# A change to a kernel

A Trainium2 kernel in raw Bass for eight cores. Each change is traced through the code before it is run; then its result is given, and at the end why.

## The inputs

From the reference program:

~~~python
D_MODEL = 1024
BATCH = 1
SEQ = 1024
DEPTH = 1
GRID_W = 64
CTX_LEN = 256
N_MLA_HEADS = 8
MLA_Q_RANK = 256
MLA_KV_RANK = 128
MLA_NOPE_DIM = 64
MLA_ROPE_DIM = 32
MLA_QK_DIM = MLA_NOPE_DIM + MLA_ROPE_DIM
MLA_V_DIM = 64
N_GLA_HEADS = 4
GLA_DK = 64
GLA_DV = 128
GLA_GATE_RANK = 16
GLA_GATE_NORM = 16.0
GLA_CHUNK = 64
D_FF = 2816
MACARON_WEIGHT = 0.5
Q_BLOCK = 128
ROPE_BASE = 10000.0
EPS = 1e-6
N_MOD = 9
D_MLA_OUT = N_MLA_HEADS * MLA_V_DIM
D_GLA_OUT = N_GLA_HEADS * GLA_DV
D_MIX = D_MLA_OUT + D_GLA_OUT
IN_SPLITS = (MLA_Q_RANK, MLA_KV_RANK + MLA_ROPE_DIM, N_GLA_HEADS * GLA_DK, N_GLA_HEADS * GLA_DK,
             D_GLA_OUT, D_GLA_OUT, 2 * GLA_GATE_RANK)
D_IN = 256 + 160 + 256 + 256 + 512 + 512 + 32
kernel_name = "hybrid_mla_gla_macaron_dit_block"
_drawn_inputs = setup_inputs
def setup_inputs(seed: int = 0) -> dict:
    key = jax.random.key(seed)
    ks = jax.random.split(key, 24)
    f32 = jnp.float32
    nrm = lambda k, shape, s: jax.random.normal(k, shape, f32) * s
    L, D = DEPTH, D_MODEL
    return {
        "x": nrm(ks[0], (BATCH, SEQ, D), 1.0),
        "c": nrm(ks[1], (BATCH, D), 1.0),
        "ctx": nrm(ks[2], (BATCH, CTX_LEN, D), 1.0),
        "c_ctx": nrm(ks[3], (D,), 1.0),
        "w_ada": nrm(ks[4], (L, D, N_MOD * D), 0.5 * D ** -0.5),
        "b_ada": nrm(ks[5], (L, N_MOD * D), 0.02),
        "norm_pre": 1.0 + nrm(ks[6], (L, 3, D), 0.05),
        "norm_post": 1.0 + nrm(ks[7], (L, 3, D), 0.05),
        "ffn1_w_in": nrm(ks[8], (L, D, 2 * D_FF), D ** -0.5),
        "ffn1_w_out": nrm(ks[9], (L, D_FF, D), D_FF ** -0.5),
        "ffn2_w_in": nrm(ks[10], (L, D, 2 * D_FF), D ** -0.5),
        "ffn2_w_out": nrm(ks[11], (L, D_FF, D), D_FF ** -0.5),
        "w_in": nrm(ks[12], (L, D, D_IN), D ** -0.5),
        "mla_q_norm": 1.0 + nrm(ks[13], (L, MLA_Q_RANK), 0.05),
        "mla_w_qb": nrm(ks[14], (L, MLA_Q_RANK, N_MLA_HEADS * MLA_QK_DIM), MLA_Q_RANK ** -0.5),
        "mla_kv_norm": 1.0 + nrm(ks[15], (L, MLA_KV_RANK), 0.05),
        "mla_w_kvb": nrm(ks[16], (L, MLA_KV_RANK, N_MLA_HEADS * (MLA_NOPE_DIM + MLA_V_DIM)), MLA_KV_RANK ** -0.5),
        "gla_w_a_fwd": nrm(ks[17], (L, GLA_GATE_RANK, N_GLA_HEADS * GLA_DK), GLA_GATE_RANK ** -0.5),
        "gla_b_a_fwd": nrm(ks[18], (L, N_GLA_HEADS * GLA_DK), 0.1),
        "gla_w_a_bwd": nrm(ks[19], (L, GLA_GATE_RANK, N_GLA_HEADS * GLA_DK), GLA_GATE_RANK ** -0.5),
        "gla_b_a_bwd": nrm(ks[20], (L, N_GLA_HEADS * GLA_DK), 0.1),
        "gla_norm": 1.0 + nrm(ks[21], (L, GLA_DV), 0.05),
        "w_out": nrm(ks[22], (L, D_MIX, D), D_MIX ** -0.5),
    }
def setup_inputs(seed=0):
    import zlib
    import numpy as np
    out = dict(_drawn_inputs(seed))
    spreads = {}
    factors = {'norm_post': 2.913,
     'mla_q_norm': 8.0,
     'mla_kv_norm': 8.0,
     'gla_b_a_fwd': 6.474,
     'gla_b_a_bwd': 6.363,
     'gla_norm': 20.797}
    for name, (base, spread) in spreads.items():
        noise = np.random.default_rng([zlib.crc32(name.encode()), seed]).standard_normal(out[name].shape)
        drawn = base * np.exp(spread * noise) if base else spread * noise
        out[name] = __import__('jax').numpy.asarray(drawn.astype(out[name].dtype))
    for name, factor in factors.items():
        out[name] = (out[name] * factor).astype(out[name].dtype)
    return out
~~~

## The kernel

This version passes the check below. Parts that the changes do not touch are left out, as marked.

~~~python
from contextlib import ExitStack
import numpy as np
import concourse.bass as bass
from concourse import mybir
CORES = 8
P = 128
D = 1024
DK = D // P
LAT = 1024
CTX = 256
TOK = LAT + CTX
FF = 2816
FJ = FF // P
HEADS, NOPE, ROPE, VD = 8, 64, 32, 64
QK = NOPE + ROPE
QRANK, KVRANK = 256, 128
GH, GDK, GDV, GRANK = 4, 64, 128, 16
GATES = GH * GDK
# ... lines 19 to 21 left out
BANK = 512
# ... lines 23 to 31 left out
CHUNKS = [(0, 512, 0), (512, 512, 0), (1024, 256, 1)]
# ... lines 33 to 36 left out
def split3(pe, acc, w, x, start, stop):
    pe.matmul(acc, w[0], x[0], start=start, stop=False)
    pe.matmul(acc, w[0], x[1], start=False, stop=False)
    return pe.matmul(acc, w[1], x[0], start=False, stop=stop)
def flat(ap):
    return ap.rearrange("p a b -> p (a b)")
def build(nc, x_t, cond, cond_cols, w_shift, w_ada, b_ada, pre, post, f1_in, f1_out, f2_in, f2_out, w_ks, w_tm, w_ow,
          rope_wa, consts_d, mask_d, gnorm_d, w_qb, w_kvb, w_out, out):
    with ExitStack() as ctx:
        def sem(name):
            return ctx.enter_context(nc.semaphore(name))
# ... lines 48 to 50 left out
        def put(name, shape, dt, at=None):
            size = int(np.prod(shape[1:])) * (1 if dt == U8 else 4)
            at = plan["at"] if at is None else at
            t = nc.alloc_sbuf_tensor_at(name, list(shape), dt, offset=at)
            plan["at"] = at + -(-size // 32) * 32
            assert plan["at"] <= end, (name, plan["at"] - end)
            return t
        bank = ctx.enter_context(nc.psum_tensor("bank", [P, 8, BANK], F32))
        ones = put("ones", [P, P], F32)
# ... lines 60 to 75 left out
        def kb(n):
            return arena + n * 1024
# ... lines 78 to 113 left out
        a_hi = [put(f"a_hi{c}", [P, DK, w], F32R, at=kb((40, 72, 104)[c])) for c, (_, w, _) in enumerate(CHUNKS)]
        a_lo = [put(f"a_lo{c}", [P, DK, w], F32R, at=kb((56, 88, 112)[c])) for c, (_, w, _) in enumerate(CHUNKS)]
# ... lines 116 to 118 left out
        UW = BANK + CTX
# ... lines 120 to 130 left out
        own = put("own", [P, D], F32, at=kb(4))
# ... lines 132 to 145 left out
        tm_raw = put("tm_raw", [P, DK, 3 * GATES], F32, at=kb(120))
        tm_lo = put("tm_lo", [P, DK, 3 * GATES], F32R, at=kb(120))
        assert plan["at"] == kb(144)
        ks_hi = put("ks_hi", [P, DK, 2 * P], F32R, at=kb(172))
# ... lines 150 to 159 stand in the diff
        kv_ring = put("kv_ring", [P, 4, 3 * GATES], F32, at=kb(177))
        zo = put("zo", [P, 4, P], F32, at=kb(153))
        cum = put("cum", [P, 4, P], F32)
# ... lines 163 to 321 left out
            dve.wait_ge(gains_done, 1)
        class Norms:
            def __init__(self, n, room, steps, post_s, pre_s):
# ... lines 325 to 345 stand in the diff
            kind, c = q.steps[n]
            if kind == "post":
# ... lines 348 to 359 stand in the diff
            link(act, "act", act.activation(r, bank[:, norm_bank(q, n), 0:w], ACT.Ln, bias=eps[:, :], scale=1.0 / D))
            act.activation(r, r, ACT.Exp, scale=-0.5).then_inc(q.rooted, 1)
        def norm_high(act, q, c, k):
            _, w, which = CHUNKS[c]
            if k == 0:
                act.wait_ge(gains_done, q.pre_s + 2)
            act.wait_ge(q.scaled, q.steps.index(("pre", c)) * DK + k + 1)
            act.activation(a_hi[c][:, k], q.room.tmp[:, k % 2, 0:w], ACT.Identity,
                           bias=mods[:, 3 * q.pre_s, k, which:which + 1]).then_inc(q.hi, 1)
        def norm_scale(dve, q, n, k):
            kind, c = q.steps[n]
            _, w, which = CHUNKS[c]
            if k == 0:
                dve.wait_ge(q.rooted, n + 1)
# ... lines 374 to 395 left out
        n2 = Norms("n2", room1, [(kind, c) for c in (0, 2, 1) for kind in ("post", "pre")], 0, 1)
        NCH, N2_STEPS = len(CHUNKS), len(n2.steps)
        H = FJ
# ... lines 399 to 410 left out
        s_comb, s_hi_s, s_lo_s, p_mm, p1_s, u_s, silu_s, uo_s, uh_s, ul_s = (
            sem(n) for n in ("s_comb", "s_hi", "s_lo", "p_mm", "p1", "u_add", "silu", "u_done", "u_high", "u_low"))
        u_out = [sem(f"u_out{i}") for i in range(5)]
        def adds_before(n):
            return NU * (n - 1)
# ... lines 416 to 425 left out
        def x_load(sp, q):
# ... lines 427 to 429 left out
            t0 = 0 if q == 0 else BANK
# ... lines 431 to 436 left out
        def n1_split(q, k):
            if q == 1:
                return bc_hi[:, k], bc_lo[:, k]
            hi, lo = (((b_hi[0], b_lo[0]), (b_hi[1], b_lo[1])) if q == 0 else
# ... lines 441 to 459 left out
        def n1_rooted(act, q):
            act.wait_ge(n1_stat, DK * (q + 1))
            r = n1_rstd(q)
            link(act, "act", act.activation(r, n1_bank(q), ACT.Ln, bias=eps[:, :], scale=1.0 / D))
            act.activation(r, r, ACT.Exp, scale=-0.5).then_inc(n1_root, 1)
# ... lines 465 to 474 left out
        def n1_low(dve, q, k):
            dve.wait_ge(b_hi_s, DK * q + k + 1)
            c = int(q == 1)
            hi, lo = n1_split(q, k)
# ... lines 479 to 509 left out
        def w1_load(sp, n):
            pair, half = divmod(n, 2)
            if n == 1:
                sp.wait_ge(n1_stat, DK * 3)
            if n >= 2:
                sp.wait_ge(s_lo_s, entry(n - 1, 0))
            for i in range(2):
                sp.dma_start(w1_raw[:, n % 2, i], f1_in[2 * (2 * pair + i) + half]).then_inc(w1_in[n % 2], 16)
# ... lines 518 to 533 left out
        def s_high(act, n, e):
            g = entry(n, e)
            if n == 0 or S_AT[e] is None:
                act.wait_ge(w1_in[n % 2], 32 * (n // 2 + 1))
            else:
                act.wait_ge(s_comb, 4 * (n - 1) + S_AT[e] + 1)
            if g >= RING:
                entry_read(act, g - RING)
            act.activation(s_hi[g % RING][:, :, :], s_source(n, e), ACT.Copy).then_inc(s_hi_s, 1)
        def s_low(dve, n, e):
            g = entry(n, e)
            dve.wait_ge(s_hi_s, g + 1)
            dve.tensor_tensor(s_lo[g % RING][:, :, :], s_source(n, e), s_hi[g % RING][:, :, :].bitcast(F32), ALU.subtract)\
                .then_inc(s_lo_s, 1)
# ... lines 548 to 561 left out
        def product(pe, n, i):
# ... lines 563 to 573 left out
            hi, lo = s_of(n, i)
# ... lines 575 to 577 left out
        def context_product(pe, n, tile):
# ... lines 579 to 588 left out
            for k in range(DK):
                hi, lo = s_of(n, (((0, 1), (7, 6)) if n else ((0, 1), (2, 3)))[tile][k // 4])
# ... lines 591 to 636 left out
        def first_scalar(act):
# ... lines 638 to 675 left out
            for n in range(1, H):
# ... lines 677 to 679 left out
                if n > 1:
                    s_high(act, n, 3)
# ... lines 682 to 694 stand in the diff
                    s_high(act, n + 1, 0)
                    s_high(act, n + 1, 1)
# ... lines 697 to 700 left out
                if n + 1 < H:
                    s_high(act, n + 1, 2)
                if value:
                    silu(n, 2, 6)
                    silu(n, 3, 7)
# ... lines 706 to 713 stand in the diff
                dve.tensor_tensor(out, a, bank[:, b], ALU.add).then_inc(u_s, 1)
            def place(n, b, own):
                if n % 2:
                    return own[:, :]
                rows_out(dve, b, n // 2)
                return v_block(b)
            def times(n, b, own, adds):
                if n % 2 == 0:
                    return
                dve.wait_ge(u_s, adds_before(n) + adds)
                dve.wait_ge(silu_s, 5 if n == 1 else 5 * (n // 2) + b + 1)
                dve.tensor_tensor(v_block(b), v_block(b), own[:, :], ALU.mult).then_inc(uo_s, 1)
# ... lines 726 to 780 left out
            for n in range(1, H):
                value = n % 2 == 0
                def unit(i):
                    if (n, i) in UNIT_AT:
                        ada_unit(dve, UNIT_AT[n, i])
# ... lines 786 to 830 stand in the diff
                def unit_load(i):
                    if (n, i) in UNIT_AT and UNIT_AT[n, i] + 1 < len(UNITS):
                        ada_load(sp, UNIT_AT[n, i] + 1)
                if not gate:
                    u_store(sp, n - 1, 3)
                unit_load(0)
# ... lines 837 to 844 stand in the diff
                if n == H - 1:
                    for s in range(4):
# ... lines 847 to 860 left out
        Y_A = [(0, mh, j) for mh in range(2) for j in range(FJ)]
# ... lines 862 to 864 left out
        U_LOADS = 2 * len(Y_STEPS) // 4
# ... lines 866 to 884 left out
        def u_load(sp, s):
# ... lines 886 to 899 left out
            t0, w = (0, UW) if c == 0 else (UW, BANK)
            for dst, src in ((u_hi, u_h), (u_lo, u_l)):
                sp.dma_start(dst[s % 4][:, 0:w].bitcast(F32), src[j, :, t0:t0 + w]).then_inc(u_in[s % 4], 16)
        def y_high(act, s):
            act.wait_ge(w2_in[s % 4], 16 * (W2_BEFORE + s // 4 + 1))
            if s >= 4:
                y_read(act, s - 4)
            elif s == 0:
                act.wait_ge(s_lo_s, entry(H, 0))
            act.activation(w2_hi[:, s % 4], w2_raw[:, s % 4], ACT.Copy).then_inc(y_w_hi, 1)
        def y_low(dve, s):
            dve.wait_ge(y_w_hi, s + 1)
            if s < 4:
                entry_read(dve, entry(H - 1, 3 + s // 2))
            dve.tensor_tensor(w2_lo[:, s % 4], w2_raw[:, s % 4], w2_hi[:, s % 4].bitcast(F32), ALU.subtract)\
                .then_inc(y_w_lo, 1)
        def y_product(pe, s):
# ... lines 917 to 927 stand in the diff
                    if j == 0:
                        claim(pe, ("y", c, m))
                    last = split3(pe, bank[:, y_bank(c, m), 0:x.stop - x.start],
                                  (w2_hi[:, s % 4, i * P:(i + 1) * P], w2_lo[:, s % 4, i * P:(i + 1) * P]),
                                  (u_hi[s % 4][:, x], u_lo[s % 4][:, x]), j == 0, j == FJ - 1)
                    if j == FJ - 1:
                        last.then_inc(b_full(("y", c, m)), 1)
            if j < FJ - 1:
                last.then_inc(y_mm, 1)
# ... lines 937 to 939 left out
        def many(kind, *n):
            return [(kind, i) for i in n]
        def mixed():
            after = {s: [] for s in range(len(Y_STEPS))}
            def at(s, *items):
                after[s].extend(items)
            B = len(Y_A)
            at(8, ("ksl", 0), ("x", 0))
            at(12, ("x", 2))
            at(21, *(("ev", (c, m)) for m in range(4) for c in (0, 2)))
            at(43, *(("ev", (c, m)) for m in range(4, DK) for c in (0, 2)))
            at(B + 2, ("x", 1))
# ... lines 952 to 971 stand in the diff
            for s in range(len(Y_STEPS)):
                if s + 2 < len(Y_STEPS):
# ... lines 974 to 993 stand in the diff
        RAW, OW_SLOTS = 4, 4
        MIX = mixed()
# ... lines 996 to 1012 left out
        turns, had = {}, [0] * 8
        def turn(name, b):
            turns[name] = b, had[b]
            had[b] += 1
        six = 0
        for kind, i in MIX + STEPS:
            if kind == "y":
                _, mh, j = Y_STEPS[i]
                if j == 0:
                    for m in range(4 * mh, 4 * mh + 4):
                        for c, _ in y_chunks(i):
                            turn((kind, c, m), y_bank(c, m))
# ... lines 1025 to 1033 stand in the diff
            elif kind == "lv":
                turn(("lv", i, 0), 4)
                turn(("lv", i, 1), 5)
# ... lines 1037 to 1043 left out
        for kind, i in STEPS:
# ... lines 1045 to 1047 left out
        bank_full = [sem(f"bank_full{b}") for b in range(8)]
# ... lines 1049 to 1051 left out
        def claim(pe, name):
            b, n = turns[name]
            if n:
                pe.wait_ge(bank_free[b], n)
            return bank[:, b]
        def full(eng, name):
            b, n = turns[name]
            eng.wait_ge(bank_full[b], n + 1)
            return bank[:, b]
        def claim_norm(pe, n):
            pe.wait_ge(bank_free[6 + n], 2)
        def freed(eng, name):
            b, n = turns[name]
            eng.wait_ge(bank_free[b], n + 1)
        def b_full(name):
# ... lines 1067 to 1072 stand in the diff
                pe.wait_ge(wide_free[g], n)
            else:
                for b in range(3 * g, 3 * g + 3):
# ... lines 1076 to 1089 left out
        tm_in = [*((u_in[i], U_LOADS) for i in range(4)), (sem("tm_in4"), 0)]
        wq_in, wkv_in, mask_in, rope_in, gnorm_in = (sem(f"{n}_in") for n in ("wq", "wkv", "mask", "rope", "gnorm"))
        ow_hi_s, ks_lo_s, ow_lo_s, ow_mm, tm_hi_s, tm_lo_s, ga_out, own_ones, own_out, qa_scaled, gate_out = (
            sem(n) for n in ("ow_hi", "ks_lo_s", "ow_lo_s", "ow_mm", "tm_hi_s", "tm_lo_s", "ga_out", "own_ones", "own_out",
                             "qa_scaled", "gate_out"))
# ... lines 1095 to 1109 left out
        KS_LOADS, LOADS = 4, 20
# ... lines 1111 to 1119 left out
        def stat(name, n=0, width=1):
# ... lines 1121 to 1152 left out
        def raw_load(sp, l):
            if l == 0:
                sp.wait_ge(p_mm, steps_before(H))
# ... lines 1156 to 1166 stand in the diff
                t0, w, _ = CHUNKS[c]
                sp.dma_start(xin[c][:, :, :], x_t[:, :, t0:t0 + w]).then_inc(x_again[c][0], 16)
            for kind, i in MIX:
# ... lines 1170 to 1173 left out
                    xin_load(i)
                if kind == "ksl":
                    for l in range(KS_LOADS):
# ... lines 1177 to 1187 stand in the diff
                sp.wait_ge(tm_hi_s, k - TM_IN + 1)
                tm_load(k)
            full(sp, ("side", 1))
# ... lines 1191 to 1226 left out
        def second_tensor(pe):
            def h(i):
                acc = claim(pe, ("h", i))
                pe.wait_ge(n2.rooted, 2)
# ... lines 1231 to 1249 stand in the diff
                pe.wait_ge(ow_lo_s, r + 1)
                last = split3(pe, acc, (a_hi[0][:, k, 0:P], a_lo[0][:, k, 0:P]),
                              split_of(KS_LOADS + r)[0:2], k == 0, k == DK - 1)
                last.then_inc(ow_mm if k < DK - 1 else b_full(name), 1)
            def gT(_):
# ... lines 1255 to 1258 left out
                last.then_inc(b_full(("gT", 0)), 1)
            def kT(_):
# ... lines 1261 to 1265 left out
            def zo_(_):
# ... lines 1267 to 1344 left out
            def kvs(c):
                t0, w, _ = CHUNKS[c]
# ... lines 1347 to 1413 left out
            def row(i):
                pe.wait_ge(gains_done, 4)
                col = (gain_post[:, 1], gain_pre[:, 2], mods[:, 6], gain_post[:, 2])[i]
                for half in range(2):
# ... lines 1418 to 1421 left out
                    last.then_inc(b_full(("row", i, half)), 1)
# ... lines 1423 to 1426 left out
            def mT(_):
                acc = flat(wide_claim(pe, ("mT", 0)))
                for name in (("pv", HEADS - 1), ("pv", HEADS - 2), ("o", 0)):
                    freed(pe, name)
# ... lines 1431 to 1438 stand in the diff
                do.get(kind, skip)(i)
            assert wide % 2 == 0
            pe.wait_ge(wide_free[0], wide // 2)
# ... lines 1442 to 1497 left out
        def second_scalar(act):
            def copy(dst, src):
                return act.activation(dst, src, ACT.Copy)
            def root(name, width):
# ... lines 1502 to 1507 left out
            def h(i):
                if i == 0:
                    act.wait_ge(n2.scaled, 2 * DK)
                    full(act, ("h", 1))
                src = full(act, ("h", i))
# ... lines 1513 to 1524 stand in the diff
                act.wait_ge(own_out, 1)
                link(act, "act", act.activation(src[:, 0:QRANK], src[:, 0:QRANK], ACT.Square, accum_out=stat("qa")))
                root("qa", QRANK).then_inc(b_free(("oa", 0)), 1)
            def og(_):
                src = full(act, ("og", 0))
                act.activation(gg, src, ACT.Silu).then_inc(b_free(("og", 0)), 1)
                act.preload_act_table_set(EXP_LN)
            def ts(k):
                if k == 0:
                    act.wait_ge(n2.scaled, N2_STEPS * DK)
                    full(act, ("og", 0))
                landed, loads = tm_in[k % TM_IN]
                act.wait_ge(landed, 16 * (loads + k // TM_IN + 1))
                copy(tm_hi[:, k], tm_raw[:, k]).then_inc(tm_hi_s, 1)
            def gT(_):
                src = full(act, ("gT", 0))
                copy(flat(gq[:, :, :]), src[:, 0:2 * P]).then_inc(b_free(("gT", 0)), 1)
            def kT(_):
                src = full(act, ("kT", 0))
                copy(flat(gk[:, :, :]), src[:, 0:2 * P]).then_inc(b_free(("kT", 0)), 1)
            def zo_(_):
# ... lines 1546 to 1571 left out
            def E(t):
# ... lines 1573 to 1575 left out
                act.activation(decayed[:, t % 2], src, ACT.Exp, scale=1 / GATE_NORM).then_inc(b_free(("E", t)), 1)
            def T(_):
                src = full(act, ("T", 0))
                act.activation(stat("decay", 0, GH)[0:GDK], src[0:GDK, 0:GH], ACT.Exp, scale=1 / GATE_NORM)\
                    .then_inc(b_free(("T", 0)), 1)
            def kvs(c):
# ... lines 1582 to 1589 stand in the diff
                link(act, "act", act.activation(r, src[:, 0:w], ACT.Ln, bias=eps[:, :], scale=1.0 / KVRANK))
                act.activation(r, r, ACT.Exp, scale=-0.5).then_inc(b_free(("kvs", c)), 1)
            def wq(_):
                act.wait_ge(wq_in, 16)
                full(act, ("gk", 7))
                copy(wq_hi[:, :, :], wq_raw[:, :, :]).then_inc(wq_hi_s, 1)
            def wkv(_):
# ... lines 1597 to 1600 left out
                copy(wkv_hi[:, :], wkv_raw[:, :]).then_inc(wkv_hi_s, 1)
            def qT(_):
                freed(act, ("qT", 0))
                copy(qn_hi[:, :, :], qn[:, :, :]).then_inc(qn_hi_s, 1)
# ... lines 1605 to 1667 left out
            def g1_high(g, halves=HALVES):
# ... lines 1669 to 1676 left out
                for x in halves:
                    copy(g1_hi[g % 2][:, x], g1_raw[g % G_SLOTS][:, x]).then_inc(g1_hi_s, 1)
            def skip(_):
                pass
            do = {"gT": gT, "kT": kT, "zo": zo_, "tm": tm,
                  "ld": ld, "g1": lambda i: g1_high(0, HALVES[i:i + 1]), "qd": qd, "z": z, "E": E, "T": T, "kvs": kvs, "wq": wq, "wkv": wkv, "qT": qT, "kvn": kvn,
                  "q": q, "rot": rot, "V": V, "K": K, "exp": exp, "t": t_, "o": o, "row": row, "mT": mT, "wo": wo}
            def own_high(r):
                hi, _, src = split_of(KS_LOADS + r)
                act.wait_ge(raw_in[(KS_LOADS + r) % RAW], 16 * ((KS_LOADS + r) // RAW + 1))
                if r >= OW_SLOTS:
                    own_read(act, r - OW_SLOTS)
                copy(hi, src).then_inc(ow_hi_s, 1)
            def scaled_(x):
                n, k = x
                kind, c = n2.steps[n]
# ... lines 1693 to 1699 stand in the diff
                mix_do.get(kind, skip)(i)
            for kind, i in STEPS:
                do.get(kind, skip)(i)
            for k in range(4, DK):
                wo(k)
            def g2_high(g):
# ... lines 1706 to 1710 left out
                copy(g2_hi[:, g % 2], g2_raw[g % G_SLOTS][:, :, :]).then_inc(g2_hi_s, 1)
# ... lines 1712 to 1747 left out
            act.activation(sq_junk[:, :], y, ACT.Square, accum_out=stat("y2")).then_inc(own_sq, 1)
            act.wait_ge(own_sq, 2)
            root("y2", D).then_inc(own_root, 1)
        def minus_on(dve):
            def minus(dst, src, hi):
                return dve.tensor_tensor(dst, src, hi.bitcast(F32), ALU.subtract)
            def own_low(r):
                hi, lo, src = split_of(KS_LOADS + r)
                dve.wait_ge(ow_hi_s, r + 1)
                minus(lo, src, hi).then_inc(ow_lo_s, 1)
            return minus, own_low
# ... lines 1759 to 1765 stand in the diff
                if c == 2:
                    dve.tensor_copy(dst, src[r, 0:w]).then_inc(b_free(("side", c)), 1)
# ... lines 1768 to 1771 left out
                dve.tensor_tensor(dst, dst, src[r, 0:w], ALU.add).then_inc(b_free(("side", c)), 1)
            def oa(_):
                freed(dve, ("oa", 0))
                dve.tensor_scalar(q_a, q_a, stat("qa"), None, ALU.mult).then_inc(qa_scaled, 1)
            def ts(k):
                dve.wait_ge(tm_hi_s, k + 1)
                minus(tm_lo[:, k], tm_raw[:, k], tm_hi[:, k]).then_inc(tm_lo_s, 1)
            def zo_(_):
# ... lines 1780 to 1962 left out
                dve.scalar_tensor_tensor(out=mix[:, x], in0=src[:, VD:2 * VD], scalar=stat("sum", h), in1=mix[:, x],
                                         op0=ALU.mult, op1=ALU.add).then_inc(b_free(("pv", h)), 1)
# ... lines 1965 to 1978 left out
            def evacuate(x):
                c, m = x
                src = full(dve, ("y", c, m))
                dve.tensor_copy(res[c][:, m], src[:, 0:CHUNKS[c][1]]).then_inc(b_free(("y", c, m)), 1)
            def scaled_(x):
                n, k = x
                if n2.steps[n][0] == "post":
# ... lines 1986 to 1988 left out
                    if k == DK - 1:
                        norm_add(dve, n2, n, k)
                else:
                    if k >= 2:
# ... lines 1993 to 2000 stand in the diff
            for kind, i in MIX:
                mix_do.get(kind, skip)(i)
# ... lines 2003 to 2054 left out
            dve.scalar_tensor_tensor(out=h_tok[:, :], in0=tmp[:, :], scalar=stat("y2"), in1=h_tok[:, :], op0=ALU.mult,
                                     op1=ALU.add).then_inc(own_sum, 1)
        def second_pool(pool):
            pool.wait_ge(p_mm, steps_before(H))
            for l in range(KS_LOADS):
                hi, lo, src = split_of(l)
# ... lines 2061 to 2067 stand in the diff
            pool.memset(keep[:, :], 1.0).then_inc(filled, 1)
            pool.wait_ge(filled, CONST_FILLS + 1)
            for b in range(3):
                last = pool.memset(keep[:, b * P:b * P + 1], 0.0)
            last.then_inc(filled, 1)
            pool.wait_ge(n2.scaled, N2_STEPS * DK)
# ... lines 2074 to 2122 left out
        def _(act):
# ... lines 2124 to 2136 left out
                n1_square(act, 1, k)
            for k in range(DK):
                n1_high(act, 0, k)
# ... lines 2140 to 2149 stand in the diff
        def _(pe):
            pe.wait_ge(filled, CONST_FILLS)
            for k in range(DK):
# ... lines 2153 to 2159 left out
        def _(dve):
# ... lines 2161 to 2173 left out
            minus, own_low = minus_on(dve)
# ... lines 2175 to 2181 left out
def lay_out(x, c, ctx, c_ctx, w_ada, b_ada, norm_pre, norm_post, ffn1_w_in, ffn1_w_out, ffn2_w_in, ffn2_w_out, w_in,
# ... lines 2183 to 2195 left out
    at = np.cumsum([0, QRANK, KVRANK, ROPE, GATES, GATES, GH * GDV, GH * GDV, 2 * GRANK])
# ... lines 2197 to 2210 left out
    kv = mla_w_kvb[0].reshape(P, HEADS, 2, NOPE)
# ... lines 2212 to 2218 left out
    for core in range(CORES):
        order = (np.arange(LAT) + core * P) % LAT
        own = {"x_t": np.concatenate([x[0][order], ctx[0]]).T.reshape(DK, P, TOK).transpose(1, 0, 2)}
# ... lines 2222 to 2253 left out
~~~

## The check

Each version is built for the chip and then run in the instruction-level simulator with its race detector on. The run must end, and the outputs must be finite and agree with the reference within bounds. A version can fail by a data race, a semaphore race, a deadlock, NaN or inf, wrong values, a read of memory that it has not written, or a refusal by the build. The simulator fills memory that was never written with NaN and refuses most reads of bytes that still belong to an earlier tile.

## Change 1, to the kernel above

~~~diff
--- before.py
+++ after.py
@@ -150,10 +150,10 @@
         ks_lo = put("ks_lo", [P, DK, 2 * P], F32R)
         RAW, OW_SLOTS = 4, 4
         ks_raw = put("ks_raw", [P, 4, BANK], F32, at=kb(189))
-        OW_AT = (138, 32, 36, 132)
-        ow_hi = [put(f"ow_hi{i}", [P, BANK], F32R, at=kb(OW_AT[i])) for i in range(OW_SLOTS)]
-        ow_lo = [put(f"ow_lo{i}", [P, BANK], F32R, at=kb(OW_AT[i] + 2)) for i in range(OW_SLOTS)]
-        raw = [put(f"raw{i}", [P, BANK], F32, at=kb(OW_AT[i] + 2)) for i in range(OW_SLOTS)]
+        OW_AT = ((138, 140), (32, 34), (36, 38), (191, 196))
+        ow_hi = [put(f"ow_hi{i}", [P, BANK], F32R, at=kb(OW_AT[i][0])) for i in range(OW_SLOTS)]
+        ow_lo = [put(f"ow_lo{i}", [P, BANK], F32R, at=kb(OW_AT[i][1])) for i in range(OW_SLOTS)]
+        raw = [put(f"raw{i}", [P, BANK], F32, at=kb(OW_AT[i][1])) for i in range(OW_SLOTS)]
         kvx = put("kvx", [P, TOK], F32, at=kb(189))
         side = put("side", [P, TOK], F32)
         assert plan["at"] == kb(199)
@@ -325,21 +325,42 @@
                 self.room, self.steps, self.post_s, self.pre_s = room, steps, post_s, pre_s
                 if self.posts():
                     self.added = sem(f"{n}_added")
-                self.hi, self.lo, self.squared, self.stat, self.rooted, self.scaled = (
-                    sem(f"{n}_{x}") for x in ("hi", "lo", "squared", "stat", "rooted", "scaled"))
+                self.hi, self.lo, self.squared, self.summed, self.stat, self.rooted, self.scaled = (
+                    sem(f"{n}_{x}") for x in ("hi", "lo", "squared", "summed", "stat", "rooted", "scaled"))
             def posts(self):
                 return [c for kind, c in self.steps if kind == "post"]
         def norm_bank(q, n):
             return 6 + n % 2
+        SUMMED = 4
         def norm_sq(q, n, k):
+            if n < SUMMED and k == 0:
+                return q.room.rstd[:, n % 2]
             return sq_first[:, k] if n == 0 else q.room.sq[:, k % 2]
+        def norm_stats(n):
+            return n if n < SUMMED else SUMMED + (n - SUMMED) * DK
+        def norm_accumulate(dve, q, n, k):
+            w = CHUNKS[q.steps[n][1]][1]
+            dve.wait_ge(q.squared, n * DK + k + 1)
+            if k >= 2:
+                dve.wait_ge(q.summed, n * (DK - 1) + k - 1)
+            acc = norm_sq(q, n, 0)[:, 0:w]
+            dve.tensor_tensor(acc, acc, norm_sq(q, n, k)[:, 0:w], ALU.add).then_inc(q.summed, 1)
+        def norm_bank_claim(pe, q, n):
+            if n >= 2:
+                pe.wait_ge(q.rooted, n - 1)
+            else:
+                claim_norm(pe, n)
+        def norm_total(pe, q, n):
+            w = CHUNKS[q.steps[n][1]][1]
+            norm_bank_claim(pe, q, n)
+            pe.wait_ge(q.summed, (n + 1) * (DK - 1))
+            pe.matmul(bank[:, norm_bank(q, n), 0:w], ones[:, :], norm_sq(q, n, 0)[:, 0:w], start=True,
+                      stop=True).then_inc(q.stat, 1)
         def norm_sum(pe, q, n, k):
             w = CHUNKS[q.steps[n][1]][1]
             pe.wait_ge(q.squared, n * DK + k + 1)
-            if n >= 2 and k == 0:
-                pe.wait_ge(q.rooted, n - 1)
-            if n < 2 and k == 0:
-                claim_norm(pe, n)
+            if k == 0:
+                norm_bank_claim(pe, q, n)
             pe.matmul(bank[:, norm_bank(q, n), 0:w], ones[:, :], norm_sq(q, n, k)[:, 0:w], start=(k == 0),
                       stop=(k == DK - 1)).then_inc(q.stat, 1)
         def norm_square(act, q, n, k):
@@ -348,12 +369,19 @@
                 freed(act, ("y", c, k))
             else:
                 act.wait_ge(q.added, q.posts().index(c) * DK + k + 1)
-            if n * DK + k >= 2 and n:
-                act.wait_ge(q.stat, n * DK + k - 1)
+            if n < SUMMED:
+                if k == 0 and n >= 2:
+                    act.wait_ge(q.scaled, (n - 1) * DK)
+                if k and n:
+                    act.wait_ge(q.summed, n * (DK - 1) + max(k - 2, 0))
+            elif n == SUMMED and k < 2:
+                act.wait_ge(q.summed, n * (DK - 1))
+            else:
+                act.wait_ge(q.stat, norm_stats(n) + k - 1)
             act.activation(norm_sq(q, n, k)[:, 0:CHUNKS[c][1]], res[c][:, k], ACT.Square).then_inc(q.squared, 1)
         def norm_root(act, q, n):
             w = CHUNKS[q.steps[n][1]][1]
-            act.wait_ge(q.stat, (n + 1) * DK)
+            act.wait_ge(q.stat, norm_stats(n + 1))
             if n >= 2:
                 act.wait_ge(q.scaled, (n - 1) * DK)
             r = q.room.rstd[:, n % 2, 0:w]
@@ -682,13 +710,20 @@
                     s_high(act, n, 4)
                 if value:
                     u_high(act, n - 1, 4)
+                if n == 1:
+                    for e in (5, 6, 7):
+                        s_high(act, n, e)
                 p1(n)
                 if value:
                     silu(n, 0, 1)
                 else:
                     u_high(act, n, 0)
-                for e in (5, 6, 7):
-                    s_high(act, n, e)
+                if n > 1:
+                    for e in (5, 6, 7):
+                        s_high(act, n, e)
+                if n == H - 1:
+                    for s in range(2):
+                        y_high(act, s)
                 if n == 7:
                     cond_latent_again(act)
                 if n + 1 < H:
@@ -706,8 +741,6 @@
                 else:
                     u_high(act, n, 2)
                     u_high(act, n, 3)
-            for s in range(2):
-                y_high(act, s)
             u_high(act, H - 1, 4)
         def first_vector(dve):
             def plus(out, a, b):
@@ -786,45 +819,52 @@
                 if value:
                     times_ctx(n - 1)
                     u_low(dve, n - 1, 3)
-                unit(0)
                 if n > 1:
                     s_low(dve, n, 3)
                     s_low(dve, n, 4)
+                unit(0)
                 if value:
                     u_low(dve, n - 1, 4)
+                if n == 1:
+                    for e in (5, 6, 7):
+                        s_low(dve, n, e)
                 c11(n)
+                if n > 1:
+                    s_low(dve, n, 5)
+                    s_low(dve, n, 6)
                 unit(1)
-                for e in (5, 6, 7):
-                    s_low(dve, n, e)
+                if n > 1:
+                    s_low(dve, n, 7)
                 if not value:
                     u_low(dve, n, 0)
                 if n + 1 < H:
                     for i in range(4):
                         s_sum(dve, n + 1, i)
+                    s_low(dve, n + 1, 0)
                 unit(2)
-                if n + 1 < H:
-                    s_low(dve, n + 1, 0)
                 u2(n)
                 u4(n)
                 c12(n)
                 if n + 1 < H:
                     s_low(dve, n + 1, 1)
+                else:
+                    for s in range(2):
+                        y_low(dve, s)
                 if not value:
                     u_low(dve, n, 1)
-                unit(3)
                 u3(n)
                 c22(n)
+                unit(3)
                 if n + 1 < H:
                     s_low(dve, n + 1, 2)
                 if not value:
                     u_low(dve, n, 2)
                 c21(n)
-            for s in range(2):
-                y_low(dve, s)
             times_ctx(H - 1)
             u_low(dve, H - 1, 3)
             u_low(dve, H - 1, 4)
         def first_sync(sp):
+            w1_load(sp, 2)
             ada_load(sp, 0)
             for n in range(1, H):
                 gate = n % 2 == 1
@@ -837,8 +877,8 @@
                 if not gate:
                     u_store(sp, n - 1, 4)
                 unit_load(1)
-                if n + 1 < H:
-                    w1_load(sp, n + 1)
+                if n + 2 < H:
+                    w1_load(sp, n + 2)
                 if gate:
                     u_store(sp, n, 0)
                 unit_load(2)
@@ -917,11 +957,12 @@
             c_, mh, j = Y_STEPS[s]
             if s == 0:
                 pe.wait_ge(p1_s, H - 1)
-                pe.wait_ge(u_s, adds_before(H))
             pe.wait_ge(y_w_lo, s + 1)
             pe.wait_ge(u_in[s % 4], 32 * (s // 4 + 1))
             for i in range(4):
                 m = 4 * mh + i
+                if s == 0:
+                    pe.wait_ge(u_s, adds_before(H - 1) + (1, 6, 6, 7)[i])
                 if s == 0 and i == 3:
                     pe.wait_ge(uo_s, 5 * (H // 2))
                 for c, x in y_chunks(s):
@@ -952,20 +993,22 @@
             at(B + 21, *(("ev", (1, m)) for m in range(4)))
             for k in range(DK):
                 at(B + k // 4, ("sq", (0, k)))
-                at(B + 5 + k, ("sq", (1, k)))
-                at(B + 14 + k // 2, ("sq", (2, k)))
-                at(B + 26 + k // 2, ("sq", (3, k)))
-                at(B + 3 + k, ("sc", (0, k)))
-                at(B + 24 + k // 2, ("sc", (2, k)))
-            at(B + 2, ("root", 0))
-            at(B + 13, ("root", 1), *many("h", 0, 1))
-            at(B + 18, ("root", 2))
+                at(B + 4 + k, ("sc", (0, k)))
+                at(B + 6 + k, ("sq", (1, k)))
+                at(B + 16 + k // 2, ("sq", (2, k)))
+                at(B + 28 + k // 2, ("sq", (3, k)))
             for k in range(DK + 2):
-                at(B + 14 + k, ("sc", (1, k)))
-                at(B + 32 + k // 2, ("sc", (3, k)))
+                at(B + 16 + k, ("sc", (1, k)))
+            for k in range(DK):
+                at(B + 26 + k // 2, ("sc", (2, k)))
+            for k in range(DK + 2):
+                at(B + 34 + k // 2, ("sc", (3, k)))
+            for n, x in enumerate((2, 14, 20, 32)):
+                at(B + x, ("acc", n))
+                at(B + x + 1, ("sum", n), ("root", n))
+            at(B + 17, *many("h", 0, 1))
             at(B + 24, *many("hc", 0, 1))
-            at(B + 30, ("root", 3))
-            at(B + 38, *many("owl", *range(OW_SLOTS - 1)))
+            at(B + 38, *many("owl", *range(OW_SLOTS)))
             for k in range(4):
                 at(B + 40 + k, ("sq", (4, k)))
             order = []
@@ -974,20 +1017,44 @@
                     order.append(("w", s + 2))
                 order.append(("y", s))
                 order += after[s]
-            own = [x for r in range(2 * DK) for x in [("ow", r), ("own", r), ("owl", r + OW_SLOTS)]
-                   if x[0] != "owl" or x[1] < 2 * DK]
-            order += [("kv", 0), *(("ev", (1, m)) for m in range(4, DK)), ("owl", OW_SLOTS - 1),
-                      *(("sq", (4, k)) for k in range(4, DK)), ("root", 4), ("side", 0), ("kvc", 0), ("kv", 2),
-                      ("side", 2)]
+            order += many("ow", 0, 1, 2, 3)
+            order += [("ev", (1, m)) for m in range(4, DK)]
+            for k in range(4):
+                order += [("sq", (4, 4 + k)), ("own", k)]
+            order += [("root", 4), *many("owl", *range(4, 8)), *many("tml", *range(4))]
+            parts = [("kq", (c, m, k)) for c in (0, 2) for m in range(2) for k in range(DK)]
+            def some(n):
+                nonlocal order, parts
+                order, parts = order + parts[:n], parts[n:]
+            some(2)
             for k in range(DK):
-                order += [("sc", (4, k))] + ([("sq", (5, k - 2))] if k >= 2 else [])
-            order += [("sq", (5, DK - 2)), ("sq", (5, DK - 1)), ("sidec", 0), ("kvc", 2), *own[0:3 * 4], ("root", 5),
-                      ("sidec", 2), *own[3 * 4:3 * 8]]
-            rest = own[3 * 8:]
-            for k in range(DK + 2):
-                order += [("sc", (5, k))] + ([x for x in rest if x[0] in ("ow", "own") and x[1] == DK + k]) + (
-                    [x for x in rest if x[0] == "owl" and x[1] - OW_SLOTS == DK + k])
-            order += [("oac", 0), ("kv", 1), ("side", 1), ("ogc", 0), *many("ts", *range(TM_IN)), ("kvc", 1),
+                order.append(("sc", (4, k)))
+                if k == DK - 1:
+                    order += many("ow", 4, 5)
+                if k:
+                    order.append(("sq", (5, k - 1)))
+                some(1)
+            order += [("ow", 6), ("sq", (5, DK - 1)), ("root", 5), ("ow", 7), ("kvc", 0)]
+            for r in range(4, 8):
+                order += [("own", r), ("owl", r + 4)]
+            for k in range(DK + 4):
+                if 2 <= k < DK + 2:
+                    order.append(("owh", 6 + k))
+                if k < DK + 2:
+                    order.append(("sc", (5, k)))
+                if 3 <= k < DK + 3:
+                    order.append(("owd", 5 + k))
+                if 2 <= k < DK + 2:
+                    order += [("kq", (1, m, k - 2)) for m in range(2)]
+                if k >= 4:
+                    order.append(("own", 4 + k))
+                    if 8 + k < 2 * DK:
+                        order.append(("owl", 8 + k))
+                some(3 if k < 2 else 2)
+                if k == 6:
+                    order.append(("sidec", 0))
+            assert not parts
+            order += [("kvc", 2), ("sidec", 2), ("oac", 0), ("ogc", 0), *many("ts", *range(TM_IN)), ("kvc", 1),
                       ("sidec", 1), *many("ts", *range(TM_IN, DK))]
             return order
         TM_IN = 5
@@ -1025,9 +1092,12 @@
             elif kind == "own":
                 if i % DK == 0:
                     turn(("oa" if i < DK else "og", 0), 5 if i < DK else 4)
-            elif kind in ("h", "kv", "side", "gT", "zo", "kT"):
-                turn((kind, i), {"h": 4 + i, "kv": (4, 0, 5)[i], "side": (1, 2, 3)[i], "gT": 4, "zo": 5,
-                                 "kT": 4}[kind])
+            elif kind == "kq":
+                c, m, k = i
+                if k == 0:
+                    turn((("kv", "side")[m], c), ((4, 0, 3), (1, 2, 3))[m][c])
+            elif kind in ("h", "gT", "zo", "kT"):
+                turn((kind, i), {"h": 4 + i, "gT": 4, "zo": 5, "kT": 4}[kind])
             elif kind == "tm":
                 turn(("gv", i), 2 * (i % 2))
                 turn(("gk", i), 2 * (i % 2) + 1)
@@ -1067,6 +1137,9 @@
             return bank_full[turns[name][0]]
         def b_free(name):
             return bank_free[turns[name][0]]
+        def kq_bank(name, c):
+            t0 = CTX if name == "side" and c == 2 else 0
+            return bank[:, turns[name, c][0], t0:t0 + CHUNKS[c][1]]
         def wide_claim(pe, name):
             g, n = wide_turns[name]
             if n:
@@ -1156,11 +1229,13 @@
             if l == KS_LOADS:
                 sp.wait_ge(n2.scaled, 4 * DK)
             if l == KS_LOADS + 3:
-                full(sp, ("y", 1, DK - 1))
+                sp.wait_ge(ks_lo_s, KS_LOADS)
             if l >= KS_LOADS + RAW:
                 own_read(sp, l - KS_LOADS - RAW)
             sp.dma_start(split_of(l)[2], w_ks[l] if l < KS_LOADS else w_ow[l - KS_LOADS]).then_inc(raw_in[l % RAW], 16)
         def second_sync(sp):
+            def tm_load(k):
+                sp.dma_start(tm_raw[:, k], w_tm[k]).then_inc(tm_in[k % TM_IN][0], 16)
             def xin_load(c):
                 if c == 0:
                     sp.wait_ge(p_mm, steps_before(H))
@@ -1177,11 +1252,10 @@
                         raw_load(sp, l)
                 if kind == "owl":
                     raw_load(sp, KS_LOADS + i)
-            def tm_load(k):
-                sp.dma_start(tm_raw[:, k], w_tm[k]).then_inc(tm_in[k % TM_IN][0], 16)
-            full(sp, ("y", 1, DK - 1))
-            for k in range(4):
-                tm_load(k)
+                if kind == "tml":
+                    if i == 0:
+                        full(sp, ("y", 1, DK - 1))
+                    tm_load(i)
             full(sp, ("og", 0))
             tm_load(4)
             for k in range(TM_IN, DK):
@@ -1231,19 +1305,22 @@
                 for k in range(4):
                     last = pe.transpose(acc[:, k * P:(k + 1) * P], res[0][:, 4 * i + k, 0:P], ident)
                 last.then_inc(b_full(("h", i)), 1)
-            def kv_or_side(name, c, m):
-                w = CHUNKS[c][1]
-                acc = claim(pe, (name, c))[:, 0:w]
-                pe.wait_ge(ks_lo_s, KS_LOADS)
-                if c != 1:
+            def kq(c, m, k):
+                name, w = ("kv", "side")[m], CHUNKS[c][1]
+                if k == 0 and not (m and c == 2):
+                    claim(pe, (name, c))
+                acc = kq_bank(name, c)
+                if c == 0 and m == 0 and k == 0:
+                    pe.wait_ge(ks_lo_s, KS_LOADS)
+                if c == 1:
+                    pe.wait_ge(n2.lo, 2 * DK + k + 1)
+                elif k == 0:
                     pe.wait_ge(n2.lo, DK * (c // 2 + 1))
                 x = slice(m * P, (m + 1) * P)
-                for k in range(DK):
-                    if c == 1:
-                        pe.wait_ge(n2.lo, 2 * DK + k + 1)
-                    last = split3(pe, acc, (ks_hi[:, k, x], ks_lo[:, k, x]), (a_hi[c][:, k], a_lo[c][:, k]), k == 0,
-                                  k == DK - 1)
-                last.then_inc(b_full((name, c)), 1)
+                last = split3(pe, acc, (ks_hi[:, k, x], ks_lo[:, k, x]), (a_hi[c][:, k], a_lo[c][:, k]), k == 0,
+                              k == DK - 1)
+                if k == DK - 1:
+                    last.then_inc(b_full((name, c)), 1)
             def own_col(r):
                 name, k = ("oa" if r < DK else "og", 0), r % DK
                 acc = claim(pe, name) if k == 0 else bank[:, turns[name][0]]
@@ -1431,8 +1508,11 @@
                 turned(acc, mix).then_inc(w_full(("mT", 0)), 1)
             def skip(_):
                 pass
-            do = {"h": h, "kv": lambda c: kv_or_side("kv", c, 0), "side": lambda c: kv_or_side("side", c, 1),
-                  "own": own_col, "y": lambda s: y_product(pe, s), "sq": lambda x: norm_sum(pe, n2, *x), "gT": gT, "kT": kT, "zo": zo_,
+            def sq_(x):
+                if x[0] >= SUMMED:
+                    norm_sum(pe, n2, *x)
+            do = {"h": h, "kq": lambda x: kq(*x), "own": own_col, "y": lambda s: y_product(pe, s), "sq": sq_,
+                  "sum": lambda n: norm_total(pe, n2, n), "gT": gT, "kT": kT, "zo": zo_,
                   "tm": tm, "lv": lv, "z": z, "E": E, "T": T, "S": S, "o": o, "kvs": kvs, "qT": qT, "q": q, "V": V,
                   "K": K, "s": s, "t": t_, "pv": pv, "row": row, "mT": mT}
             for kind, i in MIX + STEPS:
@@ -1513,12 +1593,12 @@
                 copy(h_tok[:, i * BANK:(i + 1) * BANK], src).then_inc(b_free(("h", i)), 1)
             def kv(c):
                 t0, w, _ = CHUNKS[c]
-                src = full(act, ("kv", c))
-                copy(kvx[:, t0:t0 + w], src[:, 0:w]).then_inc(b_free(("kv", c)), 1)
+                full(act, ("kv", c))
+                copy(kvx[:, t0:t0 + w], kq_bank("kv", c)).then_inc(b_free(("kv", c)), 1)
             def side_(c):
                 t0, w, _ = CHUNKS[c]
-                src = full(act, ("side", c))
-                copy(side[0:2 * GRANK, t0:t0 + w], src[0:2 * GRANK, 0:w]).then_inc(ga_out, 1)
+                full(act, ("side", c))
+                copy(side[0:2 * GRANK, t0:t0 + w], kq_bank("side", c)[0:2 * GRANK]).then_inc(ga_out, 1)
             def oa(_):
                 src = full(act, ("oa", 0))
                 copy(own[:, 0:BANK], src).then_inc(own_out, 1)
@@ -1582,8 +1662,8 @@
                 t0, w, _ = CHUNKS[c]
                 if c == 0:
                     full(act, ("gk", 7))
-                    for i in range(NCH):
-                        freed(act, ("kv", i))
+                    for x in (("kv", 0), ("kv", 1), ("side", 2)):
+                        freed(act, x)
                     act.activation(kv_sq[:, :], kvx[:, :], ACT.Square).then_inc(kv_squared, 1)
                 src = full(act, ("kvs", c))
                 r = kv_r[:, t0:t0 + w]
@@ -1693,7 +1773,7 @@
                 if kind == "pre" and k < DK:
                     norm_high(act, n2, c, k)
             mix_do = {"w": lambda s: y_high(act, s), "sq": lambda x: norm_square(act, n2, *x),
-                      "root": lambda n: norm_root(act, n2, n), "sc": scaled_, "hc": h, "ow": own_high, "kvc": kv,
+                      "root": lambda n: norm_root(act, n2, n), "sc": scaled_, "hc": h, "ow": own_high, "owh": own_high, "kvc": kv,
                       "sidec": side_, "oac": oa, "ogc": og, "ts": ts}
             act.preload_act_table_set(EXP_LN)
             for kind, i in MIX:
@@ -1759,7 +1839,8 @@
         def second_vector(dve, minus, own_low):
             def side_(c):
                 t0, w, _ = CHUNKS[c]
-                src = full(dve, ("side", c))
+                full(dve, ("side", c))
+                src = kq_bank("side", c)
                 dve.wait_ge(ga_out, SIDE_ORDER[c])
                 r, sine = slice(NOPE, QK), slice(QK, P)
                 dst = side[r, t0:t0 + w]
@@ -1993,8 +2074,12 @@
                         norm_low(dve, n2, n, k - 2)
                     if k < DK:
                         norm_scale(dve, n2, n, k)
-            mix_do = {"w": lambda s: y_low(dve, s), "ev": evacuate, "sc": scaled_,
-                      "ow": own_low, "sidec": side_, "oac": oa, "ts": ts}
+            def sq_(x):
+                n, k = x
+                if n < SUMMED and k >= 2:
+                    norm_accumulate(dve, n2, n, k - 1)
+            mix_do = {"w": lambda s: y_low(dve, s), "ev": evacuate, "sc": scaled_, "sq": sq_,
+                      "acc": lambda n: norm_accumulate(dve, n2, n, DK - 1), "ow": own_low, "owd": own_low, "sidec": side_, "oac": oa, "ts": ts}
             do = {"zo": zo_, "ld": ld, "g1": lambda i: g1_low(0, (i,)), "lv": lv, "G": G, "qd": qd, "z": z, "R": R,
                   "E": E, "S": S, "o": o, "kvn": kvn, "wq": wq, "wkv": wkv, "qT": qT, "q": q, "V": V, "K": K,
                   "max": maximum, "t": t_, "pv": pv, "mT": mT, "wo": wo}
@@ -2061,7 +2146,7 @@
                 pool.wait_ge(raw_in[l % RAW], 16 * (l // RAW + 1))
                 link(pool, "pool", pool.tensor_copy(hi, src))
                 pool.tensor_tensor(lo, src, hi.bitcast(F32), ALU.subtract).then_inc(ks_lo_s, 1)
-            pool.wait_ge(ow_lo_s, 2 * DK)
+            full(pool, ("og", 0))
             pool.memset(side[2 * GRANK:2 * GRANK + 1, :], 1.0).then_inc(own_ones, 1)
             pool.wait_ge(own_ones, 1)
             full(pool, ("side", 1))
@@ -2140,10 +2225,11 @@
                 n1_square(act, 2, k)
                 if k == 2:
                     n1_rooted(act, 1)
-            n1_rooted(act, 2)
             for q in (1, 2):
                 for k in range(DK):
                     n1_high(act, q, k)
+                    if q == 1 and k == 3:
+                        n1_rooted(act, 2)
             first_scalar(act)
             second_scalar(act)
         @block.tensor
~~~

### Trace

1. The hunks, in order.
 - `OW_AT`: slot 3 moves to `ow_hi3` at 191 and `raw3`/`ow_lo3` at 196 KiB.
 - `Norms`: new semaphore `summed`. Steps 0 to 3 sum squares on Vector into `room.rstd[:, n % 2]`, then one matmul to bank 6 or 7. Waits in `norm_square` and `norm_root` are renumbered.
 - First phase: `s_high`, `s_low`, `y_high`, `y_low`, units and `w1_load` are reordered.
 - `y_product`: the wait on `u_s` is split by i.
 - `mixed`: new order; items `acc`, `sum`, `kq`, `owh`, `owd`, `tml`.
 - Turns: `kv` on banks 4, 0, 3; `side` on banks 1, 2, 3. `kq_bank` puts side 2 at columns 256 to 511.
 - `raw_load`, `tm_load`, `kq`, Scalar's `kv`, `side_`, `kvs`, Vector's `side_`, `sq_`, Pool's memset wait and `n1_rooted(act, 2)` follow.

2. Slot 3's bytes. `ks_raw` is 189 to 197, `kvx` 189 to 194 and `side` 194 to 199 KiB. `ow_hi3` at 191 to 193 equals `kvx` columns 512 to 1023; `raw3` at 196 to 198 equals `side` columns 512 to 1023. Does a load overwrite `ks_raw` too soon? `sp.wait_ge(ks_lo_s, KS_LOADS)` follows Pool's last read of it. Do chunk copies hit the slot? `kvc 0` writes 189 to 191, `sidec 0` writes 194 to 196, and chunk 2 writes columns 1024 and up. Chunk 1 is copied after all own columns. Pool's memset now waits for `full(pool, ("og", 0))`, after the last own product. Closed against these buffers.

3. The accumulator. Act's `sq(n,0)` writes `rstd`; Vector's item `sq(n,k)` adds square k-1 for k = 2..7, and `acc` adds square 7. That is 7 adds, matching `(n + 1) * (DK - 1)`. Slot reuse: for n=1, k=3 the wait is 7+1=8, the add of square 1, which held slot 1. For k=7 it is 7+5=12, the add of square 5. At k=1 it is 7, all of step 0. For n=2, k=0, `scaled >= 8` ends the reads of `rstd[0]`. The dependent adds wait through `summed >= n*7+k-1`. Closed.

4. The `stat` counts. Totals give 1, 2, 3, 4; steps 4 and 5 then add 8 each. `norm_root` waits 1..4, then 12 and 20. `sq(4,2)` waits 4+2-1=5, the matmul of `(4,0)`; `sq(5,0)` waits 11, that of `(4,6)`. Both agree. `sq(4,0)` waits `summed >= 28`. Bank reuse is held by `rooted >= n-1`.

5. Could the mix deadlock? `sq(1,k)` at B+6+k needs the add done in `sc(0,k+1)` at B+5+k. `sq(3,7)` at B+31 follows `sc(2,7)` at B+29. `owl 0` at B+38 needs scaled 32, from `sc(3,7)` at B+37. In the tail, `owh 12` at k=6 needs own 8 (k=4) and `owl 12` (k=4); `owh 15` at k=9 needs own 11 and `owl 15` (k=7). `kq(1,m,j)` needs `lo` of j, made in `sc(5,j+2)` in the same trip and earlier. No item needs a later one here.

6. Own columns now precede all `kq`. Does own 0 read `a_lo[0]` unprotected? Beside its bank's `claim` it waits only for `ow_lo_s`. Vector's `own_low(0)` stands behind the `norm_low` calls of step 1, and the Trainium skill's PSUM page says Vector's queue is strict FIFO. Each low reads the high part it splits. The path closes on that FIFO rule.

7. First phase. `w1_load(n+2)` waits for `s_lo_s >= entry(n+1,0)`, so all lows of n are done before the n % 2 slot is overwritten. `unit_load(0)` and `unit_load(1)` stand before that wait, so `unit(1)` before `s_low 7` is fed. `y_high(0)` waits for all lows of H-1, which Vector issues before `y_low`. Which entry or bank each product touches is in left-out lines, so the split thresholds (1, 6, 6, 7) cannot be fully checked.

8. Bank 3 in the tail. `parts` has 32 items: kv 0 is 0..7, side 0 is 8..15, kv 2 is 16..23 and side 2 is 24..31. `some(2)` plus eight single items gives 10; k=0 and k=1 give 16; then two per trip. kv 2 is therefore emitted in k=2..5 and side 2 in k=6..9. Side 2's `start=True` clears bits over the bank after kv 2 is complete, and the data stays, so the values are safe. `claim` for side 2 is skipped, so nothing on TensorE waits for the reader of kv 2.

9. What holds the reader back until side 2 is finished? `kvc 2` on Scalar runs `full(act, ("kv", c))`. That waits for the bank's count after kv 2, reached at k=5; side 2 raises it once more only at k=9. The read `kq_bank("kv", c)` is bank 3, columns 0 to 255, while TensorE writes columns 256 to 511 on the same partitions.

10. Does Scalar's earlier program order supply the missing wait? Its last TensorE-dependent item before `kvc 2` is `owh 15`. There `own_read(act, r - OW_SLOTS)` asks for own 11, and its data come from `owl 15`, which asks for own 11 as well. Own 11 is issued at k=7, before that trip's `some(2)`. By then 16 + 2*5 = 26 parts have been issued, so parts 26..31, side 2's k=2..7, may all be outstanding. The `sc(5,·)` items wait on Vector, whose `owd` and `scaled` items lead to no later TensorE step. `sidec 0` needs only bank 1. Nothing orders `kvc 2` after side 2.

11. Is the overlap likely in time? After own 11 Scalar needs one load of about 2 µs and a short copy. TensorE must still issue six context parts, four 512-column latent `kq` splits, and own 12 and 13, each a three-matmul split. That is comparable work or more, so Scalar can well arrive first. The Trainium skill's PSUM page says two engines on one bank and quadrant collide even at disjoint columns, and asks for guarding by bank.

12. The later users of bank 3 are ordered: Vector's `side_` waits for `ga_out`, which Scalar raises after `kvc 2`. `kvs` waits for `freed` of side 2, behind both. Banks 4, 0, 1 and 2 go through `claim` at k=0. Only the kv 2 and side 2 pair lacks an order.

13. Weighing. The norm counts, slot 3 and the queue order close. The unguarded Scalar read of bank 3 against TensorE's writes of side 2 is the one fault found, and it depends on no hidden line. The bytes are disjoint, so it appears as a bank conflict, not as stale data. The forecast is a data race of that kind; some doubt remains because it rests on overlap in one bank.

Verdict before the run: it fails with a data race (chance of passing: 30 in 100).

### Result

The version failed with a data race.

~~~text
PsumBankConflict: PSUM bank conflict (core 0): Activation READ(bank) and the earlier PE WRITE(bank) both use PSUM bank 3, partitions 0-31, and nothing orders them: the earlier instruction is PE instruction #4762 and engine Activation is only synchronized with PE instructions through #4726.
Prior Instruction I-8895 :  PE Matmult out=[dt.float32@bank_set+1792:[[4096, 128], [1, 256]]] in=[dt.float32r@a_hi2_123_set+1792:[[2048, 128], [1, 256]], dt.float32r@ks_lo_162_set+1920:[[2048, 128], [1, 128]]] start_tensor_calc=False stop_tensor_calc=True tile_size=(128, 128) tile_position=(0, 0)  update:S[bank_full3]++1
Current Instruction I-2912 : ACT Activation wait:S[bank_full3]>=5 out=[dt.float32@kvx_176_set+1024:[[1280, 128], [1, 256]]] in=[dt.float32@bank_set+1536:[[4096, 128], [1, 256]], 0, 1, 0] func=ActivationFunctionType.Copy  update:S[bank_free3]++1
~~~

## Trying a fix

Steps 9 and 10 found this: Scalar's I-2912, the `kv` 2 copy, waits for `bank_full3` at 5, while PE's #4762 (I-8895) ends side 2 in bank 3. A repair must make that copy wait for side 2's count; Vector's `side_` already does.

~~~diff
--- before.py
+++ after.py
@@ -1594,5 +1594,5 @@
             def kv(c):
                 t0, w, _ = CHUNKS[c]
-                full(act, ("kv", c))
+                full(act, ("side" if c == 2 else "kv", c))
                 copy(kvx[:, t0:t0 + w], kq_bank("kv", c)).then_inc(b_free(("kv", c)), 1)
             def side_(c):
~~~

Side 2's turn on bank 3 comes right after kv 2's, so the wait becomes 6 and covers both products. All `kq` items stand before `kvc 2`, and none of them waits for that copy, so no cycle arises. Bank 3's free counts keep their order through `ga_out`. The remaining risk is a second fault later in the run, behind left-out lines, that the conflict hid; the printed waits give no sign of one. Chance of passing: 86 in 100.

The patched version passed the check.

The run confirms that waiting for side 2's count removes the conflict and that no second fault follows in the simulator; the patched version was not run on a chip. The patch cures the fault. It gives up only the overlap of Scalar's `kv` 2 copy with side 2's products and keeps both in bank 3. The other `kv` and `side` pairs have separate banks, so no other printed place needs mending. The try's "must" is too strong: separate banks for the two groups, or an order that has side 2's first product wait for the copy, would also keep the accesses apart. Neither was run, and the second would need the items reordered, because `kvc 2` stands behind `owh 15`, which needs own 11, and own 11 is issued after side 2 has begun.

## Why change 1 failed

The rule is the Trainium skill's, from its PSUM page: no two engines on one bank and quadrant at once, even at disjoint columns. Before the change the turns gave kv 2 bank 5 and side 2 bank 3, each with its own claim, so `full(act, ("kv", c))` was enough. A chip would be harmed whenever the accesses overlap: that page measures status 1004 and wrong read data.

The trace in hindsight. Steps 8 to 10 decided it: the shared bank, the skipped claim, and `full` counting only kv 2. Step 11's tally of products after own 11 (6 + 4 + 2 splits of three matmuls) equals the message's gap of 36 instructions, #4762 less #4726; its judgement of which engine arrives first was an estimate.

Step 6 is false in "Own columns now precede all `kq`": only own 0 to 3 do. Own 4 to 7 follow the first ten parts, and own 8 to 15 are interleaved with the rest or come after them. Its finding for own 0 does not depend on this.

Step 13 goes too far in "it depends on no hidden line": the body of `own_read` and part of `norm_scale` are left out, and step 10 needs them to say that Scalar has no later order with TensorE. The message supplies this, since Activation is synchronized with PE only through #4726.

Step 7 left the thresholds (1, 6, 6, 7) open on left-out lines; the patched version keeps them and passed, which settles them for the simulator's check only.

To carry over. When two accumulation groups are packed into disjoint columns of one PSUM bank on the same quadrants, check that every other engine's read of the first group is ordered against all of the second group's matmuls. It is enough that the second group's first matmul waits for the read, which is what a claim gives, or that the read waits for the second group's last matmul.
